# A change to a kernel

A Trainium2 kernel in raw Bass. Each change is traced through the code before it is run; then its result is given, and at the end why.

## The inputs

From the reference program:

~~~python
D_MODEL = 1024
BATCH = 1
SEQ = 256
DEPTH = 2
N_META = 16
N_HEADS = 16
N_KV_HEADS = 4
HEAD_DIM = 64
GQA_GROUP = N_HEADS // N_KV_HEADS
WINDOW = 128
BLOCK = 128
FRONT_PAD = (-N_META) % BLOCK
POOL_WINDOWS = (2, 4, 8, 16)
N_POOL_GROUPS = len(POOL_WINDOWS)
POOL_GROUP_DIM = D_MODEL // 8
POOL_DIM = N_POOL_GROUPS * POOL_GROUP_DIM
Q_DIM = N_HEADS * HEAD_DIM
KV_DIM = N_KV_HEADS * HEAD_DIM
IN_COLS = POOL_DIM + Q_DIM + 2 * KV_DIM + 2 * D_MODEL
SPLITS = [POOL_DIM, POOL_DIM + Q_DIM, POOL_DIM + Q_DIM + KV_DIM,
          POOL_DIM + Q_DIM + 2 * KV_DIM, POOL_DIM + Q_DIM + 2 * KV_DIM + D_MODEL]
D_FF = ((8 * D_MODEL // 3 + 127) // 128) * 128
RMS_EPS = 1e-6
NEG_INF = -1e30
FFN1_PRE, FFN1_POST, MIX_PRE, MIX_POST, FFN2_PRE, FFN2_POST = range(6)
kernel_name = "hybrid_pool_swa_gated_macaron"
_drawn_inputs = setup_inputs
def setup_inputs(seed: int = 0) -> dict:
    key = jax.random.key(seed)
    ks = jax.random.split(key, 13)
    nrm = lambda k, shape, fan_in: jax.random.normal(k, shape, jnp.float32) * (fan_in ** -0.5)
    x = jax.random.normal(ks[0], (BATCH, SEQ, D_MODEL), jnp.float32)
    meta_tokens = jax.random.normal(ks[1], (N_META, D_MODEL), jnp.float32)
    norm_g = 1.0 + 0.05 * jax.random.normal(ks[2], (DEPTH, 6, D_MODEL), jnp.float32)
    ffn_w_in = nrm(ks[3], (DEPTH, 2, D_MODEL, 2 * D_FF), D_MODEL)
    ffn_w_out = nrm(ks[4], (DEPTH, 2, D_FF, D_MODEL), D_FF)
    w_in = nrm(ks[5], (DEPTH, D_MODEL, IN_COLS), D_MODEL)
    pool_w_grp = nrm(ks[6], (DEPTH, N_POOL_GROUPS, POOL_GROUP_DIM, POOL_GROUP_DIM), POOL_GROUP_DIM)
    pool_scale = 1.0 + 0.05 * jax.random.normal(ks[7], (DEPTH, POOL_DIM), jnp.float32)
    w_pool_proj = nrm(ks[8], (DEPTH, POOL_DIM, D_MODEL), POOL_DIM)
    sinks = 0.5 * jax.random.normal(ks[9], (DEPTH, N_HEADS), jnp.float32)
    w_attn_proj = nrm(ks[10], (DEPTH, Q_DIM, D_MODEL), Q_DIM)
    w_o = nrm(ks[11], (DEPTH, D_MODEL, D_MODEL), D_MODEL)
    return {"x": x, "meta_tokens": meta_tokens, "norm_g": norm_g,
            "ffn_w_in": ffn_w_in, "ffn_w_out": ffn_w_out, "w_in": w_in,
            "pool_w_grp": pool_w_grp, "pool_scale": pool_scale,
            "w_pool_proj": w_pool_proj, "sinks": sinks,
            "w_attn_proj": w_attn_proj, "w_o": w_o}
def setup_inputs(seed=0):
    import zlib
    import numpy as np
    out = dict(_drawn_inputs(seed))
    spreads = {}
    factors = {'sinks': 5.523}
    for name, (base, spread) in spreads.items():
        noise = np.random.default_rng([zlib.crc32(name.encode()), seed]).standard_normal(out[name].shape)
        drawn = base * np.exp(spread * noise) if base else spread * noise
        out[name] = __import__('jax').numpy.asarray(drawn.astype(out[name].dtype))
    for name, factor in factors.items():
        out[name] = (out[name] * factor).astype(out[name].dtype)
    return out
~~~

## The kernel

This version passes the check below. Parts that the changes do not touch are left out, as marked.

~~~python
from contextlib import ExitStack
import numpy as np
import concourse.bass as bass
from concourse import mybir
F32 = mybir.dt.float32
F32R = mybir.dt.float32r
ALU = mybir.AluOpType
ACT = mybir.ActivationFunctionType
AX_X = mybir.AxisListType.X
ds = bass.ds
P = 128
D = 1024
SEQ = 256
META = 16
T = META + SEQ
# ... lines 16 to 31 left out
B1, B2 = slice(META, META + P), slice(META + P, T)
# ... lines 33 to 43 left out
PAD = POOL_WINDOWS[-1]
# ... lines 45 to 49 left out
assert N_IN == 22 and sum(OUT_K) == KF and UNITS % RING == 0
# ... lines 51 to 53 left out
F_FFN_IN, F_FFN_OUT = (0, 54), (22, 76)
F_KV, F_Q, F_POOL, F_GATE, F_PP, F_AP, F_WO = 26, 28, 32, 34, 42, 46, 50
FINISHERS = 80
FFN_LAG = 8
TR0 = FFN_LAG - 4
NORMS = 6
# ... lines 60 to 65 stand in the diff
    return n // NORMS * sum(ADDS) + sum(ADDS[:n % NORMS])
def slopes():
    return [2.0 ** (-8.0 * (h + 1) / HEADS) for h in range(HEADS)]
def head_at(i):
    tile, side = divmod(i, 2)
    group, t = divmod(tile, 4)
# ... lines 72 to 75 left out
def unit_k(u):
    for first in U_FFN_OUT:
        if first <= u < first + N_OUT:
            return OUT_K[(u - first) % 4]
# ... lines 80 to 88 left out
def trunk(nc, x, meta_tokens, norm_g, ffn_w_in, ffn_w_out, w_in, pool_w_grp, pool_scale, w_pool_proj,
          sinks, w_attn_proj, w_o, geometry, out):
    with ExitStack() as ctx:
        def sb(name, shape, dt=F32):
            return ctx.enter_context(nc.sbuf_tensor(name, shape, dt))
        def sem(name):
            return ctx.enter_context(nc.semaphore(name))
        raw = sb("raw", [P, RING, KD * UW])
        w_hi = sb("w_hi", [P, RING, KD * UW], F32R)
        w_lo = sb("w_lo", [P, RING, KD * UW], F32R)
        h = sb("h", [P, KD, T])
        x_hi = sb("x_hi", [P, KD, T], F32R)
        x_lo = sb("x_lo", [P, KD, T], F32R)
        y = sb("y", [P, KD, T])
        sq = sb("sq", [P, 2, T])
        acc = sb("acc", [P, T])
        r = sb("r", [P, T])
        tmp = sb("tmp", [P, 2, PAD + T])
        var = sb("var", [P, 4])
        rt = sb("rt", [P, 4])
        half = sb("half", [P, 4])
        root = sb("root", [P, 4])
        first_sums = sb("first_sums", [P, 4])
        near = sb("near", [P, 4])
        gain0 = sb("gain0", [P, 1])
        halved = sb("halved", [P, 4])
        eps = sb("eps", [P, 1])
        sums = sb("sums", [P, 4])
# ... lines 117 to 122 stand in the diff
        g_next = sb("g_next", [P, KD])
        scale_cur = sb("scale_cur", [P, GROUPS])
        sink_all = sb("sink_all", [P, DEPTH * HEADS])
        sink_cur = sb("sink_cur", [P, HEADS])
        minus_sink = sb("minus_sink", [P, HEADS])
        geo = sb("geo", [P, BAND + META + GROUPS * PAD + KD])
# ... lines 129 to 134 left out
        ffn_items = [("hid_hi", [P, KF, T], F32R), ("hid_lo", [P, KF, T], F32R), ("gate_r", [P, 2, T], F32),
                     ("silu", [P, 2, T], F32), ("up_r", [P, 2, T], F32), ("hid_f", [P, 2, T], F32)]
        mix_items = [("kT", [P, 2, T], F32), ("v_tok", [P, 2, KV_DIM], F32), ("v_meta", [META, KV_DIM], F32),
# ... lines 138 to 140 left out
                     ("z_lo", [P, GROUPS, T], F32R), ("o_hi", [P, KD, T], F32R), ("o_lo", [P, KD, T], F32R),
# ... lines 142 to 145 left out
        arena = sb("arena", [P, arena_bytes // 4])
# ... lines 147 to 153 left out
        hid_hi, hid_lo, gate_r, silu, up_r, hid_f = place(ffn_items)
        (kT, v_tok, v_meta, v_pair, gates, pool_u, z_hi, z_lo, o_hi, o_lo, s_buf, pT, pT_meta, s0, stats0,
         stats, w_grp) = place(mix_items)
        h0_scaled = r
        win = tmp
        vT_pair = tmp[:, :, 0:P]
# ... lines 160 to 165 left out
        n_rows = DEPTH * NORMS * KD + DEPTH * GROUPS
# ... lines 167 to 170 left out
        bank = [ctx.enter_context(nc.psum_tensor(f"bank{b}", [P, 512], F32)) for b in range(8)]
        score_bank = (bank[2], bank[3])
        pT_bank, pTm_bank, o_bank, small = bank[4], bank[5], bank[6], bank[7]
        warm = o_bank
        S_SUM, S_BC = 0, 128
# ... lines 176 to 197 left out
        t_ready = sem("t_ready")
        xhi_ready = sem("xhi_ready")
# ... lines 200 to 202 left out
        acc_done = sem("acc_done")
        ssq_done = sem("ssq_done")
        var_ready = sem("var_ready")
        root_done = sem("root_done")
        newton = sem("newton")
        rt_ready = sem("rt_ready")
# ... lines 209 to 214 stand in the diff
        hid_ready = sem("hid_ready")
        v_spread = sem("v_spread")
        v_turned = sem("v_turned")
        v_ready = sem("v_ready")
        s0_done = sem("s0_done")
        s0_step = sem("s0_step")
# ... lines 221 to 265 left out
        def _(sp):
            sp.dma_start(first_rows[0:DEPTH * NORMS * KD, :], norm_g.rearrange("l n (k p) -> (l n k) p", p=P)
# ... lines 268 to 281 left out
            def ffn_loads(l, f):
# ... lines 283 to 296 left out
                if token_major(l, f):
# ... lines 298 to 304 left out
                    load(u0 + N_END, norm_g[l, NORMS - 1:NORMS, :].to_broadcast([P, D]), raw[:, (u0 + N_END) % RING, 0:D])
# ... lines 306 to 347 left out
            for b in range(2):
                for n in range(2):
                    c = slice(n * HALF_D, (n + 1) * HALF_D)
# ... lines 351 to 354 left out
        def _(pe):
            pe.sem_inc(unit_done, RING)
            pe.sem_inc(ssq_done, 2)
            def weights(u, k, mt):
                s = u % RING
                return [w[:, s, k * UW + mt * P:k * UW + (mt + 1) * P] for w in (w_hi, w_lo)]
# ... lines 361 to 368 left out
            def deep_pair(u, l, a_hi, a_lo, operand_ready, t, t0=0):
                unit_split(u, l)
                unit_split(u + 1, l)
                for k in range(KD):
                    operand_ready(k)
                    for c in range(4):
                        if k == 0:
                            tile_free(t + c, l, 4)
                        last = products(bank[c], weights(u + c // 2, k, c % 2), a_hi[:, k, :], a_lo[:, k, :],
                                        k == 0, k == KD - 1, t0)
                        if k == KD - 1:
                            last.then_inc(first_done if c % 2 == 0 else unit_done, 1)
# ... lines 381 to 394 stand in the diff
                            sum_part(q, l, 0)
                        if (k, c) == SPREAD_AT:
                            spread_rms(q, l)
                        w = weights(u + c // 2, k, c % 2)
                        t0 = starts[c // 2]
                        if k < HIGH_FIRST:
                            pe.matmul(bank[banks[c]][:, t0:T], w[0], x_lo[:, k, t0:T], start=False, stop=False)
                            continue
                        last = products(bank[banks[c]], w, x_hi[:, k, :], x_lo[:, k, :], False, k == KD - 1, t0)
                        if k == KD - 1:
                            last.then_inc(first_done if c % 2 == 0 else unit_done, 1)
            def first_pair():
                for c in range(2):
                    for k in range(KD):
# ... lines 409 to 419 left out
                        for mt in range(2):
                            last = products(bank[2 * c + mt], weights(c, k, mt), x_hi[:, k, :], x_lo[:, k, :],
# ... lines 422 to 424 left out
            def unit_tile(u, l, mt, b, nk, a_hi, a_lo, t0=0):
                for k in range(nk):
                    last = products(bank[b], weights(u, k, mt), a_hi[:, k, :], a_lo[:, k, :], k == 0, k == nk - 1, t0)
                last.then_inc(first_done if mt == 0 else unit_done, 1)
            def unit(u, l, t, banks, lag, nk, a_hi, a_lo, more=0, more_t=0, t0=0, between=None, fresh=False):
                unit_split(u, l, more)
                for mt in range(2):
# ... lines 432 to 435 left out
                    unit_tile(u, l, mt, banks[mt], nk, a_hi, a_lo, t0)
            def sum_part(q, l, part):
                n = l * NORMS + q
# ... lines 439 to 442 left out
                elif part == SUM_PARTS[q] - 1:
# ... lines 444 to 447 left out
                for b, (first, size) in enumerate(blocks(q, l)):
                    if 0 < part == SUM_PARTS[q] - 1 and b == 1:
                        pe.wait_ge(sq_done, (n + 1) * KD)
                    last = pe.matmul(small[:, S_SUM + b:S_SUM + b + 1], src[:, first:first + size], ones[:, 0:1],
                                     start=(part == 0 and b == 0), stop=(part == SUM_PARTS[q] - 1),
                                     skip_group_check=True)
                if part == SUM_PARTS[q] - 1:
                    last.then_inc(ssq_done, 1)
# ... lines 456 to 463 stand in the diff
                last.then_inc(bcast_done, 1)
            def x_tile(n, l):
                pe.wait_ge(xlo_ready, l * 4 * KD + n + 1)
            def x_high_tile(n, l):
                pe.wait_ge(xhi_ready, l * 4 * KD + n + 1)
            def ffn(f, l, t0=0):
                u0, tile0 = U_FFN_IN[f], T_FFN_IN[f]
                in_turn = (((4, 5), FFN_LAG), ((2, 3), 4), ((0, 1), FFN_LAG), ((2, 3), 4))
                if l + f == 0:
                    first_pair()
                else:
                    deep_three(u0, l, 4 * f, (0, 3 * KD)[f], (t0, t0, t0), FFN_BANKS)
                for j, (banks, lag) in enumerate(in_turn):
                    if j == 0 and l + f > 0:
                        continue
                    unit(u0 + 2 + j, l, tile0 + 4 + 2 * j, banks, lag, KD, x_hi, x_lo, t0=t0,
                         between=(lambda: spread_rms(4 * f, l)) if j == 0 else None, fresh=j == 1 and l + f > 0)
                with pe.Fori(0, (N_IN - 6) // 4) as i:
                    for j, (banks, lag) in enumerate(in_turn):
                        unit(u0 + 6 + j, l, tile0 + 12 + 2 * j, banks, lag, KD, x_hi, x_lo, i * 4, i * 8, t0)
# ... lines 484 to 486 left out
                for u in range(N_OUT):
# ... lines 488 to 490 left out
                    for mt in range(2):
# ... lines 492 to 495 left out
                        for k in range(OUT_K[j]):
                            kk = OUT_K0[j] + k
                            last = products(bank[2 * pair + mt], weights(u0 + u, k, mt), hid_hi[:, kk, :],
                                            hid_lo[:, kk, :], kk == 0, kk == KF - 1, t0)
                        if mt == 0 and j == 3:
                            last.then_inc(first_done, 1)
                    last.then_inc(unit_done, 1)
                sum_part(4 * f + 1, l, 1)
                sum_part(4 * f + 1, l, 2)
# ... lines 505 to 510 stand in the diff
                if i >= 2:
                    pe.wait_ge(h_tok_ready, i - 1)
                b, half_d = divmod(i, 2)
                for j in range(4):
                    last = pe.transpose(bank[6 + i % 2][:, j * P:(j + 1) * P], h[:, 4 * half_d + j, (B1, B2)[b]], ident[:, :])
                last.then_inc(h_turned, 1)
            def end_out(l):
                u0 = U_FFN_OUT[1]
                for n in range(2):
                    banks = END_BANKS[n]
                    for g, (k0, nk) in enumerate(zip(END_K0, END_K)):
# ... lines 522 to 529 left out
                        def tile(k, b):
                            cols = slice(META + b * P, META + (b + 1) * P)
                            w = [t[:, s, (k - k0) * HALF_D:(k - k0 + 1) * HALF_D] for t in (w_hi, w_lo)]
                            ps = bank[banks[b]]
                            pe.matmul(ps[:, :], hid_hi[:, k, cols], w[0], start=k == 0, stop=False)
                            pe.matmul(ps[:, :], hid_hi[:, k, cols], w[1], start=False, stop=False)
                            return pe.matmul(ps[:, :], hid_lo[:, k, cols], w[0], start=False, stop=k == KF - 1)
# ... lines 537 to 548 left out
            def turn_v(l):
                for j in range(2):
                    for b, blk in enumerate((B1, B2)):
                        pe.transpose(pT_bank[:, b * KV_DIM + j * P:b * KV_DIM + (j + 1) * P], vT[:, j, blk], ident[:, :])
                for j in range(2):
                    pe.transpose(pTm_bank[:, j * P:(j + 1) * P], vT[:, j, 0:P], ident[:, :])
                pe.wait_ge(v_spread, l + 1)
                for j in range(2):
                    last = pe.transpose(pTm_bank[:, KV_DIM + j * P:KV_DIM + (j + 1) * P], vT_pair[:, j, :], ident[:, :])
                last.then_inc(v_turned, 1)
            def rows(i):
                return slice((i % 2) * DH, (i % 2) * DH + DH)
            def scores0(l):
                for i in range(HEADS):
                    last = pe.matmul((o_bank, small)[i % 2][0:META, i // 2 * META:(i // 2 + 1) * META], qT[rows(i), i // 2, 0:META],
# ... lines 564 to 574 left out
            def turn_p(i, l):
# ... lines 576 to 579 left out
                pe.transpose(pT_bank[:, 0:P], s[:, T + META:BAND], ident[:, :])
                pe.transpose(pT_bank[:, P:2 * P], s[:, META:META + P], ident[:, :])
                last = pe.transpose(pT_bank[:, 2 * P:3 * P], s[:, META + P:T], ident[:, :])
                if i % 2 == 1:
                    c = i // 2 % 2 * P
                    last = pe.transpose(pTm_bank[:, 0:P], p_meta[:, c:c + P], ident[:, :])
                last.then_inc(pT_done, 1)
            def attend_meta(l):
# ... lines 588 to 590 left out
                for i in range(HEADS):
                    c = slice(kv_at(i) * DH, (kv_at(i) + 1) * DH)
                    last = pe.matmul(small[rows(i), i // 2 * META:(i // 2 + 1) * META], v_meta[0:META, c],
                                     p0T[0:META, i, 0:META], start=True, stop=True)
                last.then_inc(o_meta_done, 1)
            def attend(n, l):
# ... lines 597 to 602 left out
                v_cols = [slice(kv_at(i) * DH, (kv_at(i) + 1) * DH) for i in pair]
                for i in pair:
                    pe.matmul(o_bank[rows(i), META:T], v_tok[:, 0, v_cols[i % 2]], pT[:, i % 2, 0:2 * P], start=True,
                              stop=False, skip_group_check=True)
                for i in pair:
                    pe.matmul(o_bank[rows(i), META + P:T], v_tok[:, 1, v_cols[i % 2]], pT[:, i % 2, 2 * P:3 * P],
                              start=False, stop=False, skip_group_check=True)
                pe.matmul(o_bank[:, META:T], v_pair[:, n // 4, :], pT_meta[:, n % 2, :], start=False, stop=True,
                          skip_group_check=True).then_inc(o_done, 1)
            def group(g, l):
# ... lines 613 to 618 left out
                pe.matmul(small[:, S_BC:S_BC + T], w_grp[:, g, :], pool_u[:, g, PAD:], start=True, stop=True
                          ).then_inc(grp_done, 1)
            def after_kv(l, t0):
                for n in range(1, 4):
                    unit(U_Q + n, l, T_Q + 2 * n, Q_BANKS[n], (8, 6, 4, 4)[n], KD, x_hi, x_lo, t0=t0, fresh=n == 1)
                    if n == 2:
                        turn_v(l)
                unit(U_POOL, l, T_POOL, (2, 3), 2, KD, x_hi, x_lo)
                if meta_queries(l):
                    scores0(l)
                unit(U_POOL + 1, l, T_POOL + 2, (0, 1), 4, KD, x_hi, x_lo)
                def gate_tile(m):
# ... lines 631 to 633 left out
                    unit_tile(U_GATE + m // 2, l, m % 2, m % 2, KD, x_hi, x_lo, t0)
# ... lines 635 to 664 left out
                for m in range(4):
                    b = 2 * (m % 2)
                    unit(U_AP + m, l, T_AP + 2 * m, (b, b + 1), 4, KD, o_hi, o_lo, t0=t0)
                deep_pair(U_WO, l, x_hi, x_lo, lambda k: x_tile(2 * KD + k, l), t=T_WO, t0=t0)
                unit(U_WO + 2, l, T_WO + 4, (0, 1), 4, KD, x_hi, x_lo, t0=t0)
                unit_split(U_WO + 3, l)
                tile_free(T_WO + 6, l, 4)
                unit_tile(U_WO + 3, l, 0, 2, KD, x_hi, x_lo, t0)
                tile_free(T_WO + 7, l, 4)
                unit_tile(U_WO + 3, l, 1, 3, KD, x_hi, x_lo, t0)
                sum_part(3, l, 0)
                sum_part(3, l, 1)
# ... lines 677 to 682 stand in the diff
                pe.matmul(warm[:, :], ident[:, :], ident[:, :].unsqueeze(1).to_broadcast([P, 4, P]), start=True, stop=True)
            for _ in range(WARM_SHORT):
                pe.matmul(warm[:, 0:2 * P], ident[:, :], ident[:, :].unsqueeze(1).to_broadcast([P, 2, P]), start=True, stop=True)
            pe.wait_ge(inputs_in, 16 * 2)
            for k in range(KD):
                if k == 2:
                    pe.wait_ge(rows_in, 16 * 2)
                    pe.transpose(small[:, 0:n_rows], first_rows, ident[0:n_rows, 0:n_rows]).then_inc(first_T, 1)
# ... lines 691 to 694 left out
                b = bank[k]
                pe.transpose(b[:, 0:META], first_meta[:, k * P:(k + 1) * P], ident[0:META, 0:META])
                pe.transpose(b[:, B1], first_x[:, 0, k * P:(k + 1) * P], ident[:, :])
                pe.transpose(b[:, B2], first_x[:, 1, k * P:(k + 1) * P], ident[:, :]).then_inc(first_T, 1)
            for l in range(DEPTH):
                ffn(0, l)
                deep_three(U_K, l, 2, KD, (0, 0, 0 if l < DEPTH - 1 else META), KVQ_BANKS)
# ... lines 702 to 707 left out
        def _(act):
# ... lines 709 to 715 left out
                last.then_inc(hi_done, 1)
            def square(n, m, src, ready, at):
                act.wait_ge(ready, at)
                if m < 2:
                    act.wait_ge(ssq_done, n + 1)
                else:
# ... lines 722 to 728 stand in the diff
                act.activation(sq[:, 1, cut:T], last_bank[:, cut:T], ACT.Square).then_inc(sq_done, 1)
            def take_root(n):
                act.wait_ge(ssq_done, n + 2)
                act.activation(root[:, 0:3], small[:, S_SUM:S_SUM + 3], ACT.Sqrt, scale=1.0 / D, bias=eps[:, 0:1]
                               ).then_inc(root_done, 1)
            def x_high(columns, h_before, k):
                act.wait_ge(h_ready, h_before + k + 1)
                act.activation(x_hi[:, k, :], h[:, k, :], ACT.Copy, scale=columns[:, k:k + 1]).then_inc(xhi_ready, 1)
            def scale_h0(columns, by):
                act.activation(h0_scaled[:, :], h[:, 0, :], ACT.Copy, scale=columns[:, 0:1])
                act.activation(gain0[:, :], columns[:, 0:1], ACT.Copy, scale=by).then_inc(early_ready, 1)
# ... lines 740 to 751 left out
            def ffn(f, l):
# ... lines 753 to 769 left out
                def out_squares(i):
                    for m in range(2 * i, min(2 * i + 2, KD - 1)):
                        square(l * NORMS + 4 * f + 1, m, y[:, m, :], tile_read,
                               l * TILES + T_FFN_OUT[f] + m + 1 + TR0)
                    if i == 3:
                        scale_h0(g_cur[:, 2 * KD:3 * KD] if f == 0 else g_next, 0.5)
                        last_square(l * NORMS + 4 * f + 1, bank[3], l * UNITS + u0 + N_OUT + RING)
                        take_root(l * NORMS + 4 * f + 1)
# ... lines 778 to 793 left out
            def take_h(i):
                act.wait_ge(h_turned, i + 1)
                b, half_d = divmod(i, 2)
                act.activation(h_tok[:, b, half_d * HALF_D:(half_d + 1) * HALF_D], bank[6 + i % 2][:, :], ACT.Copy
                               ).then_inc(h_tok_ready, 1)
            def square_tok(n, b):
# ... lines 800 to 805 left out
                act.activation(sq_tok, bank[END_BANKS[n][b]][:, :], ACT.Square,
# ... lines 807 to 832 left out
            def take_pT(i, l):
# ... lines 834 to 837 left out
                if i % 2 == 1:
                    if i == 1:
                        act.wait_ge(consts, l + 2)
                    for b in range(2):
                        rows, cols = slice(2 * META * b, 2 * META * (b + 1)), slice(P * b, P * (b + 1))
                        last = act.activation(pT_meta[rows, i // 2 % 2, cols], pTm_bank[rows, 0:P], ACT.Copy)
# ... lines 844 to 847 left out
            def merge_hi(m, l):
                act.wait_ge(merged, l * KD + m + 1)
                act.activation(x_hi[:, m, :], gates[:, m, :], ACT.Copy, scale=0.5).then_inc(xhi_ready, 1)
            act.dma_start(first_meta, meta_tokens).then_inc(inputs_in, 16)
            act.dma_start(first_rows[DEPTH * NORMS * KD:n_rows, :], pool_scale.rearrange("l (g p) -> (l g) p", p=P)
                          ).then_inc(rows_in, 16)
            act.preload_act_table(ACT.Silu)
            def first_h(k):
                act.wait_ge(first_T, k + 1 if k < 2 else k + 2)
                act.activation(h[:, k, :], bank[k][:, 0:T], ACT.Copy).then_inc(first_odd, 1)
            def first_operand(k):
                if k % 2 == 0:
                    act.wait_ge(h_ready, k + 2)
                else:
                    act.wait_ge(first_odd, k // 2 + 1)
                act.activation(x_hi[:, k, :], h[:, k, :], ACT.Copy, scale=g_next[:, k:k + 1]).then_inc(xhi_ready, 1)
# ... lines 864 to 873 left out
            for piece in range(4):
                k = 2 * piece
                first_operand(k)
# ... lines 877 to 886 left out
            act.dma_start(sink_all[:, :], sinks.rearrange("(o l) h -> o (l h)", o=1).to_broadcast([P, DEPTH * HEADS])
# ... lines 888 to 898 left out
            for l in range(DEPTH):
                ffn(0, l)
                act.wait_ge(layer_consts, l + 2)
                pre_norm(l * NORMS + 2, g_cur[:, 2 * KD:3 * KD], l * 3 * KD + KD)
# ... lines 903 to 945 left out
                for m in range(4):
                    square(l * NORMS + 3, m, y[:, m, :], tile_read, l * TILES + T_WO + m + 1 + TR0)
                for m in range(4, 6):
                    square(l * NORMS + 3, m, y[:, m, :], tile_read, l * TILES + T_WO + m + 1 + TR0)
                scale_h0(g_cur[:, 4 * KD:5 * KD], 1.0)
                split_hi(67, l)
                square(l * NORMS + 3, 6, y[:, 6, :], tile_read, l * TILES + T_WO + 6 + 1 + TR0)
                split_hi(68, l)
                last_square(l * NORMS + 3, bank[3], l * UNITS + U_WO + 4 + RING)
                take_root(l * NORMS + 3)
                pre_norm(l * NORMS + 4, g_cur[:, 4 * KD:5 * KD], l * 3 * KD + 2 * KD)
                act.preload_act_table(ACT.Silu)
                ffn(1, l)
                if l < DEPTH - 1:
                    pre_norm(l * NORMS + NORMS, g_next, l * 3 * KD + 3 * KD)
# ... lines 961 to 963 left out
        def _(dve):
# ... lines 965 to 982 left out
            def layer_columns(l):
# ... lines 984 to 987 left out
                scales = DEPTH * NORMS * KD
                dve.tensor_copy(g_cur[:, :], g_all[:, ds(l * (NORMS * KD), NORMS * KD)])
# ... lines 990 to 995 left out
                dve.tensor_scalar(minus_sink[:, :], sink_cur[:, :], -1.0, None, ALU.mult)
                dve.tensor_scalar(half_g[:, :], g_all[:, ds(l * (NORMS * KD) + (NORMS - 1) * KD, KD)], 0.5, None, ALU.mult)
                dve.tensor_copy(g_next[:, :], g_all[:, ds(l * (NORMS * KD) + NORMS * KD, KD)]).then_inc(layer_consts, 1)
                dve.wait_ge(layer_consts, l + 2)
            def mean_square(q, l):
                if l + q == 0:
                    dve.wait_ge(first_sums_done, 3)
                    dve.tensor_scalar(var[:, 0:2], first_sums[:, 0:2], 1.0 / D, EPS, ALU.mult, ALU.add)
                    dve.tensor_scalar(var[0:META, 2:3], first_sums[0:META, 2:3], 1.0 / D, EPS, ALU.mult, ALU.add
                                      ).then_inc(var_ready, 1)
                    return
                dve.wait_ge(ssq_done, l * NORMS + q + 2)
                dve.tensor_scalar(var[:, 0:3], small[:, S_SUM:S_SUM + 3], 1.0 / D, EPS, ALU.mult, ALU.add
                                  ).then_inc(var_ready, 1)
            def post_rms(q, l):
                n = l * 3 + q // 2
                dve.wait_ge(root_done, n + 1)
                dve.tensor_scalar(var[:, 0:3], small[:, S_SUM:S_SUM + 3], 1.0 / D, EPS, ALU.mult, ALU.add)
                dve.reciprocal(near[:, 0:3], root[:, 0:3]).then_inc(newton, 1)
                dve.wait_ge(newton, n * 3 + 1)
                dve.scalar_tensor_tensor(out=halved[:, 0:3], in0=near[:, 0:3], scalar=-0.5, in1=var[:, 0:3], op0=ALU.mult,
                                         op1=ALU.mult).then_inc(newton, 1)
                dve.wait_ge(newton, n * 3 + 2)
                dve.tensor_tensor(halved[:, 0:3], halved[:, 0:3], near[:, 0:3], ALU.mult).then_inc(newton, 1)
                dve.wait_ge(newton, n * 3 + 3)
                dve.scalar_tensor_tensor(out=rt[:, 0:3], in0=halved[:, 0:3], scalar=1.5, in1=near[:, 0:3], op0=ALU.add,
                                         op1=ALU.mult).then_inc(rt_ready, 1)
            def take_rms(q, l):
                dve.wait_ge(bcast_done, l * NORMS + q + 1)
                dve.tensor_copy(r[:, :], small[:, S_BC:S_BC + T]).then_inc(r_ready, 1)
                dve.wait_ge(r_ready, l * 3 + q // 2 + 1)
            def add_square_6(q, l):
                n = l * NORMS + q
                dve.wait_ge(acc_done, adds_to(n) + KD - 3)
                dve.wait_ge(sq_done, n * KD + KD - 1)
                dve.tensor_tensor(acc[:, :], acc[:, :], sq[:, 0, :], ALU.add).then_inc(acc_done, 1)
            def x_low(at, columns, k):
                dve.wait_ge(xhi_ready, at + k + 1)
                dve.scalar_tensor_tensor(out=x_lo[:, k, :], in0=h[:, k, :], scalar=columns[:, k:k + 1],
# ... lines 1035 to 1057 stand in the diff
                normed(2)
                for k in range(2, KD):
                    update(k)
                    x_low(at, columns, k - 1)
                    if k + 1 < KD:
                        normed(k + 1)
                x_low(at, columns, KD - 1)
            def take_gate(f, l, unit, mp=0):
                for j in range(2):
                    tile_done(U_FFN_IN[f] + unit, F_FFN_IN[f] + unit, l, j, mp * 2, mp * 2)
                    dve.wait_ge(silu_done, l * 2 * KF + f * KF + unit + j + 1 + mp * 2)
                    dve.tensor_tensor(gate_r[:, j, :], bank[4 * (unit // 2 % 2) + j][:, 0:T], r[:, :], ALU.mult).then_inc(tile_read, 1)
            def take_up(f, l, unit, mp=0, banks=(2, 3)):
                for j in range(2):
                    tile_done(U_FFN_IN[f] + unit, F_FFN_IN[f] + unit, l, j, mp * 2, mp * 2)
                    dve.wait_ge(hf_ready, l * 2 * KF + f * KF + unit - 1 + j + 1 + mp * 2)
                    dve.tensor_tensor(up_r[:, j, :], bank[banks[j]][:, 0:T], r[:, :], ALU.mult).then_inc(tile_read, 1)
            def ffn(f, l):
# ... lines 1076 to 1079 left out
                else:
                    mean_square(4 * f, l)
                    dve.wait_ge(rt_ready, l * NORMS + 4 * f + 1)
# ... lines 1083 to 1085 left out
                take_up(f, l, 1, banks=FFN_BANKS[2:4] if l + f > 0 else (2, 3))
# ... lines 1087 to 1097 left out
                def take_out(i, between=None):
                    for j in range(2):
# ... lines 1100 to 1102 left out
                        if (i, j) == (3, 1):
                            dve.wait_ge(sq_done, (l * NORMS + 4 * f + 2) * KD)
                        dve.tensor_copy(y[:, 2 * i + j, :], bank[2 * (i % 2) + j][:, 0:T]).then_inc(tile_read, 1)
# ... lines 1106 to 1123 left out
            def take(u, fin, l, banks, how, last_square=None, between=None):
                for j in range(2):
# ... lines 1126 to 1130 left out
                    how(j, bank[banks[j]][:, 0:T]).then_inc(tile_read, 1)
            def spread_v(l):
                dve.wait_ge(tile_read, l * TILES + T_KV + 4 + TR0)
                dve.wait_ge(consts, l + 2)
                for side in range(2):
                    rows = slice(side * DH, (side + 1) * DH)
# ... lines 1137 to 1140 left out
            def take_q(n, l):
                def how(j, ps):
                    c = 2 * n + j
                    if meta_queries(l):
                        dve.scalar_tensor_tensor(out=qT[:, c, 0:META], in0=ps[:, 0:META], scalar=DH ** -0.5,
                                                 in1=r[:, 0:META], op0=ALU.mult, op1=ALU.mult)
                    return dve.scalar_tensor_tensor(out=qT[:, c, META:T], in0=ps[:, META:T], scalar=q_scale[:, c:c + 1],
                                                    in1=r[:, META:T], op0=ALU.mult, op1=ALU.mult)
                take(U_Q + n, F_Q + n, l, Q_BANKS[n], how)
            def take_pool(n, l):
                take(U_POOL + n, F_POOL + n, l, (2 - 2 * n, 3 - 2 * n), lambda j, ps: dve.tensor_tensor(
                    pool_u[:, 2 * n + j, PAD:], ps, r[:, :], ALU.mult))
            def take_gate_tile(m, l):
                tile_done(U_GATE + m // 2, F_GATE + m // 2, l, m % 2)
                dve.tensor_tensor(gates[:, m, :], bank[m % 2][:, 0:T], r[:, :], ALU.mult).then_inc(tile_read, 1)
# ... lines 1156 to 1159 left out
            def softmax0_shift(l):
                dve.wait_ge(s0_done, l + 1)
                dve.wait_ge(consts, l + 2)
                for side in range(2):
                    ps = (o_bank, small)[side][0:META, 0:HEADS // 2 * META].rearrange("p (c k) -> p c k", k=META)
                    last = dve.tensor_tensor(s0[0:META, side::2, 0:META], ps,
                                             causal0.unsqueeze(1).to_broadcast([META, HEADS // 2, META]), ALU.add)
# ... lines 1167 to 1170 left out
                step0(5, l, dve.tensor_tensor(p0, p0, stats0[:, 0, :].unsqueeze(2).to_broadcast([META, HEADS, META]),
                                              ALU.subtract))
            def softmax0_sum(l):
                dve.wait_ge(s0_exp, l + 1)
                step0(6, l, dve.reduce_sum(stats0[:, 3, :], p0, AX_X))
                step0(7, l, dve.tensor_tensor(stats0[:, 3, :], stats0[:, 3, :], stats0[:, 2, :], ALU.add))
            def softmax0_scale(l):
                step0(8, l, dve.reciprocal(stats0[:, 3, :], stats0[:, 3, :]))
                step0(9, l, dve.tensor_tensor(p0, p0, stats0[:, 3, :].unsqueeze(2).to_broadcast([META, HEADS, META]),
                                              ALU.mult))
                step0(10, l, dve.transpose(p0T[:, :, :].rearrange("p h k -> p (h k)"),
                                           s0[:, :, :].rearrange("p h k -> p (h k)")))
            def bias_and_max(i, l):
# ... lines 1184 to 1188 left out
                for b, keys in enumerate((slice(0, T), slice(T, BAND))):
                    last = dve.tensor_tensor_reduce(out=s[:, keys], in0=score_bank[i % 2][:, keys], in1=minus_distance[:, keys],
                                                    scale=-slopes()[head_at(i)], scalar=minus_sink[:, i:i + 1], op0=ALU.add,
                                                    op1=ALU.min, accum_out=st[:, 2 + b:3 + b])
                last.then_inc(biased, 1)
            def invert_sum(i, l):
# ... lines 1195 to 1197 left out
                dve.tensor_tensor(st[:, 4:6], st[:, 4:6], st[:, 6:8], ALU.add).then_inc(den_ready, 1)
                dve.wait_ge(den_ready, n)
                dve.reciprocal(st[:, 0:2], st[:, 4:6]).then_inc(inv_ready, 1)
            def take_o(c, l):
                dve.wait_ge(o_done, l * KD + c + 1)
                dve.tensor_copy(o_hi[:, c, META:T], o_bank[:, META:T]).then_inc(ohi_ready, 1)
                dve.wait_ge(ohi_ready, l * (KD + 1) + c + 1 + (meta_queries(l) and c > META_STEP - 2))
                dve.tensor_tensor(o_lo[:, c, META:T], o_bank[:, META:T], o_hi[:, c, META:T].bitcast(F32), ALU.subtract
                                  ).then_inc(olo_ready, 1)
            def take_o_meta(l):
                ps = small[:, 0:KD * META].rearrange("p (c k) -> p c k", k=META)
                dve.wait_ge(o_meta_done, l + 1)
                dve.tensor_copy(o_hi[:, :, 0:META], ps).then_inc(ohi_ready, 1)
# ... lines 1211 to 1213 left out
            def mix(g, l):
                dve.wait_ge(win_done, l * GROUPS + g + 1)
                dve.scalar_tensor_tensor(out=pool_u[:, g, PAD:], in0=win[:, g % 2, PAD:],
                                         scalar=1.0 / POOL_WINDOWS[g], in1=pool_u[:, g, PAD:],
                                         op0=ALU.mult, op1=ALU.subtract).then_inc(mixed_ready, 1)
            def take_z(g, l):
                dve.wait_ge(grp_done, l * GROUPS + g + 1)
                ps = small[:, S_BC:S_BC + T]
                dve.tensor_scalar(z_hi[:, g, :], ps, scale_cur[:, g:g + 1], None, ALU.mult).then_inc(zhi_ready, 1)
# ... lines 1223 to 1233 left out
            def merge_lo(m, l):
                dve.wait_ge(xhi_ready, l * 4 * KD + 2 * KD + m + 1)
# ... lines 1236 to 1238 left out
            def first_h(k):
                dve.wait_ge(first_T, k + 1 if k < 2 else k + 2)
                dve.tensor_copy(h[:, k, :], bank[k][:, 0:T]).then_inc(h_ready, 2)
# ... lines 1242 to 1252 left out
            dve.tensor_copy(g_next[:, :], small[:, 0:KD]).then_inc(layer_consts, 1)
            first_h(2)
            dve.tensor_copy(g_all[:, :], small[:, 0:n_rows]).then_inc(rows_read, 1)
# ... lines 1256 to 1271 left out
            for l in range(DEPTH):
# ... lines 1273 to 1275 left out
                dve.wait_ge(rt_ready, l * NORMS + 3)
                split_lo(41, l)
                take_rms(2, l)
                take(U_K, F_KV, l, KVQ_BANKS[0:2], lambda j, ps: dve.tensor_tensor(kT[:, j, :], ps, r[:, :], ALU.mult))
                take(U_V, F_KV + 1, l, (2, 3), lambda j, ps: dve.tensor_tensor(vT[:, j, :], ps, r[:, :], ALU.mult))
# ... lines 1281 to 1336 left out
                def take_y(n):
                    b = 2 * (n % 2)
                    take(U_WO + n, F_WO + n, l, (b, b + 1), lambda j, ps: dve.tensor_copy(y[:, 2 * n + j, :], ps),
                         (l * NORMS + 4) * KD if n == 3 else None, split_two_and_root if n == 3 else None)
# ... lines 1341 to 1347 left out
            def times_g(n, b):
                dve.wait_ge(sums_done, 2 * n + b + 1)
                c = slice(n * HALF_D, (n + 1) * HALF_D)
                dve.tensor_tensor(out_sb[:, b, c], bank[END_BANKS[n][b]][:, :], raw[:, G_SLOT, c], ALU.mult
                                  ).then_inc(yg_ready, 1)
            def add_sums(b):
                dve.wait_ge(sums_done, 3 + b)
                dve.tensor_tensor(ssq[:, b:b + 1], sums[:, b:b + 1], sums[:, 2 + b:3 + b], ALU.add).then_inc(ssq_ready, 1)
            def end_rms(b):
                c = slice(b, b + 1)
                dve.wait_ge(ssq_ready, b + 1)
                dve.tensor_scalar(var[:, c], ssq[:, c], 1.0 / D, EPS, ALU.mult, ALU.add)
# ... lines 1360 to 1362 left out
                dve.scalar_tensor_tensor(out=halved[:, c], in0=near[:, c], scalar=-0.25, in1=var[:, c], op0=ALU.mult,
                                         op1=ALU.mult).then_inc(end_step, 1)
                dve.wait_ge(end_step, b * 4 + 2)
                dve.tensor_tensor(halved[:, c], halved[:, c], near[:, c], ALU.mult).then_inc(end_step, 1)
                dve.wait_ge(end_step, b * 4 + 3)
                dve.scalar_tensor_tensor(out=rt[:, c], in0=halved[:, c], scalar=0.75, in1=near[:, c], op0=ALU.add,
                                         op1=ALU.mult).then_inc(end_step, 1)
                dve.wait_ge(end_step, b * 4 + 4)
            def final_sum(n, b):
                c = slice(n * HALF_D, (n + 1) * HALF_D)
                dve.scalar_tensor_tensor(out=out_sb[:, b, c], in0=out_sb[:, b, c], scalar=rt[:, b:b + 1], in1=h_tok[:, b, c],
                                         op0=ALU.mult, op1=ALU.add).then_inc(out_ready, 1)
# ... lines 1375 to 1393 left out
                dve.wait_ge(yg_ready, 4)
                final_sum(0, 1)
                final_sum(1, 1)
            end_out(DEPTH - 1)
        @block.gpsimd
        def _(pool):
# ... lines 1400 to 1405 stand in the diff
            pool.memset(eps[:, :], EPS)
            pool.wait_ge(win_step, 1)
            pool.affine_select(out=ident[:, :], in_=ident[:, :], compare_op=ALU.not_equal, fill=1.0, base=0,
                               pattern=[[-1, P]], channel_multiplier=1).then_inc(consts, 1)
            def add_squares(q, l):
                for m in range(1, ADDS[q] + (0 if q == 3 else 1)):
                    pool.wait_ge(sq_done, (l * NORMS + q) * KD + m + 1)
                    if m == 1:
                        pool.wait_ge(ssq_done, l * NORMS + q + 1)
                        pool.tensor_tensor(acc[:, :], sq[:, 0, :], sq[:, 1, :], ALU.add).then_inc(acc_done, 1)
                    else:
                        pool.wait_ge(acc_done, adds_to(l * NORMS + q) + m - 1)
                        pool.tensor_tensor(acc[:, :], acc[:, :], sq[:, m % 2, :], ALU.add).then_inc(acc_done, 1)
            def inverse_rms(q, l):
                pool.wait_ge(var_ready, l * 3 + q // 2 + 1)
                pool.tensor_tensor(rt[:, 0:3], var[:, 0:3], half[:, 0:3], ALU.pow).then_inc(rt_ready, 1)
            def ffn(f, l):
# ... lines 1423 to 1425 left out
                with pool.Fori(0, KF // 2) as i:
                    for j in range(2):
# ... lines 1428 to 1430 left out
                        pool.tensor_tensor(hid_hi[:, ds(i * 2 + j, 1), :].rearrange("p o t -> p (o t)"), silu[:, j, :],
                                           up_r[:, j, :], ALU.mult).then_inc(hid_hi_ready, 1)
                        pool.tensor_tensor(hid_f[:, j, :], silu[:, j, :], up_r[:, j, :], ALU.mult).then_inc(hf_ready, 1)
                        pool.wait_ge(hid_hi_ready, n + 1)
                        pool.wait_ge(hf_ready, n + 3)
                        pool.tensor_tensor(hid_lo[:, ds(i * 2 + j, 1), :].rearrange("p o t -> p (o t)"), hid_f[:, j, :],
                                           hid_hi[:, ds(i * 2 + j, 1), :].rearrange("p o t -> p (o t)").bitcast(F32),
# ... lines 1438 to 1440 left out
            def window(g, l):
                done = sum(n + 2 for n in range(g))
                src, at = pool_u[:, g, :], 0
                for d in range(g + 1):
# ... lines 1445 to 1447 left out
                    pool.tensor_tensor(dst[:, a:], src[:, a:], src[:, a - lag:PAD + T - lag], ALU.add
# ... lines 1449 to 1451 left out
                pool.tensor_tensor(src[:, PAD:2 * PAD], src[:, PAD:2 * PAD], ramp[:, g, :], ALU.mult
# ... lines 1453 to 1455 left out
            def normalise(i, l):
                s, st = s_buf[:, i % 3, :], stats[:, i % 3, :]
                pool.wait_ge(inv_ready, l * HEADS + i + 1)
                for b, keys in ((1, s[:, 0:T]), (0, s[:, T:BAND])):
                    inv = st[:, 1 - b:2 - b]
                    n, c = keys.shape[1] - META, i // 2 % 2 * P + (2 * b + i % 2) * META
                    pool.tensor_tensor(p_meta[:, c:c + META], keys[:, 0:META], inv.to_broadcast([P, META]), ALU.mult)
                    last = pool.tensor_tensor(keys[:, META:], keys[:, META:], inv.to_broadcast([P, n]), ALU.mult)
                last.then_inc(p_ready, 1)
            for l in range(DEPTH):
# ... lines 1466 to 1481 left out
                for m in range(KD):
                    pool.wait_ge(tile_read, l * TILES + T_AP + m + 1 + TR0)
                    pool.tensor_tensor(gates[:, m, :], gates[:, m, :], gates[:, KD + m, :], ALU.add
                                       ).then_inc(merged, 1)
                add_squares(3, l)
                ffn(1, l)
END_BANKS = ((4, 5), (0, 1))
# ... lines 1489 to 1495 stand in the diff
FFN_BANKS, KVQ_BANKS = (0, 1, 6, 3, 4, 5), (6, 1, 2, 3, 4, 5)
S0_STEPS, S0_SHIFTED = 10, 5
def geometry_table():
    keys = np.arange(T)
    parts = []
    for first, n_keys in ((META + P, T), (META, META + P)):
        d = (first + np.arange(P))[:, None] - keys[None, :n_keys]
# ... lines 1503 to 1525 left out
~~~

## The check

Each version is built for the chip and then run in the instruction-level simulator with its race detector on. The run must end, and the outputs must be finite and agree with the reference within bounds. A version can fail by a data race, a semaphore race, a deadlock, NaN or inf, wrong values, a read of memory that it has not written, or a refusal by the build. The simulator fills memory that was never written with NaN and refuses most reads of bytes that still belong to an earlier tile.

## Change 1, to the kernel above

~~~diff
--- before.py
+++ after.py
@@ -60,6 +60,8 @@
 FIRST_PIECES = (4, 2)
 def blocks(q, l):
     return FIRST_TOKENS if l + q == 0 else LAST_TOKENS if l == DEPTH - 1 and q >= 3 else TOKENS
+def first_columns(n):
+    return blocks(n % NORMS, n // NORMS)[1][0]
 def meta_queries(l):
     return l < DEPTH - 1
 def adds_to(n):
@@ -117,6 +119,7 @@
         ssq = sb("ssq", [P, 2])
         ident = sb("ident", [P, P])
         ones = sb("ones", [P, 1])
+        zeros = sb("zeros", [P, 1], F32R)
         g_all = sb("g_all", [P, DEPTH * NORMS * KD + DEPTH * GROUPS])
         g_cur = sb("g_cur", [P, NORMS * KD])
         half_g = sb("half_g", [P, KD])
@@ -209,6 +212,9 @@
         bcast_done = sem("bcast_done")
         r_ready = sem("r_ready")
         early_ready = sem("early_ready")
+        first_spread = sem("first_spread")
+        t_first = sem("t_first")
+        xhi_first = sem("xhi_first")
         silu_done = sem("silu_done")
         hf_ready = sem("hf_ready")
         hid_hi_ready = sem("hid_hi_ready")
@@ -381,14 +387,26 @@
             def deep_three(u, l, q, x_at, starts, banks):
                 for n in range(3):
                     unit_split(u + n, l)
+                cut = first_columns(l * NORMS + q - 1)
+                def high(c, k, first, end):
+                    w = weights(u + c // 2, k, c % 2)
+                    cols = slice(max(starts[c // 2], first), end)
+                    pe.matmul(bank[banks[c]][:, cols], w[0], x_hi[:, k, cols], start=k == 0 and c >= CUT_TILES, stop=False)
+                    pe.matmul(bank[banks[c]][:, cols], w[1], x_hi[:, k, cols], start=False, stop=False)
                 for k in range(KD):
-                    if k < HIGH_FIRST:
+                    if k == 0:
+                        pe.wait_ge(xhi_first, l * 3 + q // 2)
+                        for c in range(CUT_TILES):
+                            high(c, 0, 0, cut)
+                        x_high_tile(x_at, l)
+                        for c in range(CUT_TILES):
+                            high(c, 0, cut, T)
+                        for c in range(CUT_TILES, 6):
+                            high(c, 0, 0, T)
+                    elif k < HIGH_FIRST:
                         x_high_tile(x_at + k, l)
                         for c in range(6):
-                            w = weights(u + c // 2, k, c % 2)
-                            cols = slice(starts[c // 2], T)
-                            pe.matmul(bank[banks[c]][:, cols], w[0], x_hi[:, k, cols], start=k == 0, stop=False)
-                            pe.matmul(bank[banks[c]][:, cols], w[1], x_hi[:, k, cols], start=False, stop=False)
+                            high(c, k, 0, T)
                     x_tile(x_at + k, l)
                     for c in range(6):
                         if (k, c) == SUM_AT:
@@ -456,8 +474,15 @@
             def keep_dense(n, by):
                 for _ in range(n):
                     pe.matmul(warm[:, 0:SEQ], by[:, 0, META:META + P], by[:, 1, META:T], start=True, stop=True)
+            def open_banks(banks, by):
+                for b in banks[0:CUT_TILES]:
+                    pe.matmul(bank[b][:, 0:T], by[:, 0, META:META + P], zeros[:, 0:1].to_broadcast([P, T]), start=True, stop=False)
             def spread_rms(q, l):
                 pe.wait_ge(rt_ready, l * NORMS + q + 1)
+                if q % 2 == 1:
+                    first, n = blocks(q, l)[0]
+                    pe.transpose(bank[SPREAD_BANKS[q // 2]][:, first:first + n], rt[0:n, 0:1].to_broadcast([n, P]),
+                                 ident[0:n, 0:n]).then_inc(first_spread, 1)
                 for b, (first, n) in enumerate(blocks(q, l)):
                     last = pe.transpose(small[:, S_BC + first:S_BC + first + n], rt[0:n, b:b + 1].to_broadcast([n, P]),
                                         ident[0:n, 0:n])
@@ -505,6 +530,7 @@
                 keep_dense(WARM_RMS, hid_hi)
                 spread_rms(4 * f + 1, l)
                 keep_dense(WARM_X, hid_hi)
+                open_banks((KVQ_BANKS, FFN_BANKS)[f], hid_hi)
             def turn_h(i):
                 if i == 0:
                     pe.wait_ge(h_ready, DEPTH * 3 * KD)
@@ -677,6 +703,7 @@
                 keep_dense(WARM_RMS, o_hi)
                 spread_rms(3, l)
                 keep_dense(WARM_X, o_hi)
+                open_banks(FFN_BANKS, o_hi)
                 ffn(1, l, t0)
             pe.wait_ge(consts, 1)
             for _ in range(WARM_FIRST):
@@ -722,7 +749,7 @@
                     act.wait_ge(acc_done, adds_to(n) + max(1, m - 2))
                 act.activation(sq[:, m % 2, :], src, ACT.Square).then_inc(sq_done, 1)
             def last_square(n, last_bank, used):
-                cut = blocks(n % NORMS, n // NORMS)[1][0]
+                cut = first_columns(n)
                 act.wait_ge(unit_done, used)
                 act.wait_ge(acc_done, adds_to(n) + max(1, KD - 3))
                 act.activation(sq[:, 1, 0:cut], last_bank[:, 0:cut], ACT.Square).then_inc(sq_piece_done, 1)
@@ -1035,23 +1062,34 @@
                                          in1=x_hi[:, k, :].bitcast(F32), op0=ALU.mult, op1=ALU.subtract
                                          ).then_inc(xlo_ready, 1)
             def boundary(n, l, at, columns):
-                def normed(k):
-                    dve.scalar_tensor_tensor(out=tmp[:, k % 2, 0:T], in0=y[:, k, :],
+                spread = small[:, S_BC:S_BC + T]
+                def normed(k, first=0, end=T, by=spread, ready=t_ready):
+                    dve.scalar_tensor_tensor(out=tmp[:, k % 2, first:end], in0=y[:, k, first:end],
                                              scalar=g_cur[:, (2 * n + 1) * KD + k:(2 * n + 1) * KD + k + 1],
-                                             in1=small[:, S_BC:S_BC + T], op0=ALU.mult, op1=ALU.mult
-                                             ).then_inc(t_ready, 1)
+                                             in1=by[:, first:end], op0=ALU.mult, op1=ALU.mult
+                                             ).then_inc(ready, 1)
+                def first_operand(first, end, ready):
+                    dve.scalar_tensor_tensor(out=x_hi[:, 0, first:end], in0=tmp[:, 0, first:end], scalar=gain0[:, 0:1],
+                                             in1=h0_scaled[:, first:end], op0=ALU.mult, op1=ALU.add).then_inc(ready, 1)
                 def update(k):
                     dve.wait_ge(t_ready, l * 3 * KD + n * KD + k + 1)
                     dve.scalar_tensor_tensor(out=h[:, k, :], in0=tmp[:, k % 2, 0:T], scalar=1.0 if n == 1 else 0.5,
                                              in1=h[:, k, :], op0=ALU.mult, op1=ALU.add).then_inc(h_ready, 1)
+                first, size = blocks(2 * n + 1, l)[0]
+                cut = first + size
+                assert cut == first_columns(l * NORMS + 2 * n + 1)
+                dve.wait_ge(first_spread, l * 3 + n + 1)
+                normed(0, first, cut, bank[SPREAD_BANKS[n]], t_first)
                 dve.wait_ge(bcast_done, l * NORMS + 2 * n + 2)
-                normed(0)
+                normed(0, cut, T)
                 dve.wait_ge(early_ready, l * 3 + n + 1)
+                dve.wait_ge(t_first, l * 3 + n + 1)
+                first_operand(first, cut, xhi_first)
                 dve.wait_ge(t_ready, l * 3 * KD + n * KD + 1)
-                dve.scalar_tensor_tensor(out=x_hi[:, 0, :], in0=tmp[:, 0, 0:T], scalar=gain0[:, 0:1], in1=h0_scaled[:, :],
-                                         op0=ALU.mult, op1=ALU.add).then_inc(xhi_ready, 1)
+                first_operand(cut, T, xhi_ready)
                 update(0)
                 normed(1)
+                dve.wait_ge(xhi_first, l * 3 + n + 1)
                 dve.wait_ge(h_ready, l * 3 * KD + KD + n * KD + 1)
                 x_low(at, columns, 0)
                 update(1)
@@ -1400,6 +1438,7 @@
             pool.sem_inc(hf_ready, 2)
             pool.sem_inc(acc_done, ADDS[0])
             pool.memset(ident[:, :], 0.0).then_inc(win_step, 1)
+            pool.memset(zeros[:, :].bitcast(F32), 0.0)
             pool.memset(half[:, :], -0.5)
             pool.memset(var[:, :], 1.0)
             pool.memset(ones[:, :], 1.0)
@@ -1489,7 +1528,9 @@
 G_SLOT = (U_FFN_OUT[1] + N_END) % RING
 Q_BANKS = ((4, 5), (0, 1), (2, 3), (0, 1))
 WARM_FIRST, WARM_SHORT = 2, 1
-WARM_RMS, WARM_X = 10, 14
+WARM_RMS, WARM_X = 10, 7
+CUT_TILES = 3
+SPREAD_BANKS = (0, 2, 2)
 META_STEP = 6
 HIGH_FIRST = 2
 SUM_AT, SPREAD_AT = (6, 2), (7, 2)
~~~

### Trace

1. The diff by hunk.
   - `first_columns(n)` returns the start of block 1 and replaces the expression in `last_square`.
   - `zeros` [P,1] F32R is new, set by a pool memset.
   - Semaphores `first_spread`, `t_first` and `xhi_first` are new.
   - `deep_three` splits k=0: tiles 0..2 take columns up to `cut` after `xhi_first`, the rest after `xhi_ready`. Tiles 0..2 lose their `start`.
   - `open_banks` writes zeros with `start=True` into the first three banks of the next `deep_three`.
   - `spread_rms` with odd q adds a transpose of block 0 into `bank[SPREAD_BANKS[q // 2]]`.
   - `open_banks` is called after each of the three post-norm spreads.
   - `boundary` splits `normed(0)` and the x_hi chunk 0 write in two.
   - Constants: `WARM_X` 14 to 7, `CUT_TILES` 3, `SPREAD_BANKS` (0, 2, 2).

2. Is `zeros` written before PE reads it? The memset follows the ident memset on pool and precedes the `affine_select` that increments `consts`. PE runs `pe.wait_ge(consts, 1)` first. The Trainium skill's TensorE page gives GPSIMD as strict FIFO per Q7 core, and its GPSIMD page says an instruction completes only when all eight cores are done. The `consts` increment therefore comes after each core's share of the memset. `win_step` counts do not move.

3. Are the new semaphore counts right? `spread_rms` is called with odd q = 1, 3 in each layer, and 5 in layer 0.
   - `first_spread` reaches 1, 2, 3 in layer 0 and 4, 5 in layer 1. DVE waits `l*3+n+1`: 1, 2, 3, 4, 5.
   - `t_first` and `xhi_first` rise once per boundary, giving the same numbers.
   - PE waits `xhi_first` at `l*3 + q//2`: q=2,l=0 gives 1; q=4,l=0 gives 2; q=0,l=1 gives 3; q=2,l=1 gives 4; q=4,l=1 gives 5. Each is the boundary just before.
   - `t_ready` and `xhi_ready` still rise once for k=0, on the second piece. Old targets hold. Each new semaphore has one incrementing engine.

4. Is `cut` the same on both sides? PE calls `first_columns(l*NORMS+q-1)`: n = 1, 3, 5, 7, 9. DVE uses `l*NORMS+2*n+1`: 1, 3, 5, 7, 9. Block 0's end is asserted equal. The blocks constants are left out. The last layer with q>=3 uses `LAST_TOKENS`, while n=7 is q=1 and takes `TOKENS`.

5. Do columns below `first` matter in the last layer, n=1? If `first` is META, tmp, and so x_hi chunk 0, are not refreshed in 0:16. `update(0)` and `x_low` read them, but those bytes hold older values: tmp was used as `win` and `vT_pair`, x_hi by `merge_hi`. `mix` waits `win_done` and `merge_lo` waits `xhi_ready`, so DVE is ordered after those writers. PE's `max(starts[c // 2], first)` begins at t0 in `ffn(1, l, t0)`, so useful columns are untouched.

6. Are the spread banks free? At q=1 bank 0 held output tile 4; at q=3 and 5 bank 2 held tile 6. PE waits `rt_ready`. That follows `root_done`, hence `take_root`, which comes after the square of tile 6 that waited `tile_read` past tile 6. All reads of tiles 4 to 6 are therefore complete. Tile 7 sits in bank 3 and is not touched.

7. Are the opened banks free, and distinct from what DVE reads?
   - After q=1: KVQ 6, 1, 2; DVE reads bank 0 and small (7). No overlap.
   - After q=3 and 5: FFN 0, 1, 6; DVE reads bank 2 and 7. No overlap.
   - Banks 0, 1, 2 held tiles 4, 5, 6, read as in step 6. Bank 6 is `warm`, last written by PE itself.
   - Bank 3 may still be copied to y by DVE when PE starts, but it is c=3 in both tuples and is written after `x_high_tile(x_at, l)`. That increment follows the bank 3 copy on DVE, and the bank 3 square is covered by the `sq_done` wait before the copy.

8. Is the spread bank rewritten while DVE reads it? PE passes `xhi_first`, which follows `t_first`, which marks the end of DVE's read. Bank 0 returns only with `Q_BANKS[1]` and bank 2 with `in_turn` j=1, both after `deep_three`.

9. Do the sums stay right? The opening matmul covers 128 partitions and columns 0:272: bits cleared over the bank, zeros written, bits set there. Then 0:128 and 128:272 (or 16:144 and 144:272) add w_hi and w_lo products with `start=False`. The Trainium skill's PSUM page says a write without `first_mm` adds where the bit is set. Tiles 3..5 start on their first matmul, and their second adds. At k=1 all six run full width. The x_lo product for k<2 is still issued. The stationary operand is finite `hid_hi` or `o_hi`, the same slice `keep_dense` read, so zero times it is zero.

10. Could the group check object to pieces of an opened group? Every piece is in the same bank and the same 128 partitions, and no other start enters that bank before the final `stop`. `attend` and `sum_part`, which pass `skip_group_check`, mix partition ranges or issue later stops. In the last layer, after q=3, columns 0:16 are opened but never covered by the stopping matmul. The skill gives `last_mm` no hardware effect; a column-exact builder check would be stricter, and no printed line shows one.

11. Are operands legal? The moving operand is a step-0 F32R view of 272 columns, within one bank's 512. The memset writes through a F32 bitcast, and zero is exact in either form. `normed` reads one PSUM tensor. The new transpose is fp32 with a matching identity.

12. Do DVE's own dependencies hold? The first `first_operand` follows waits on `early_ready` (h0_scaled, gain0) and `t_first`; the second follows `t_ready`. `update(0)` reads both tmp halves after both waits. `x_low(at, columns, 0)` waits `xhi_first` and `xhi_ready`. The earlier overwrite of x_hi chunk 0 follows `first_spread`, which PE issues after all matmuls that used x_hi. PE reading 0:cut beside DVE writing cut:T touches disjoint bytes.

13. Weighing: no fault was followed to a failure. The riskiest access is PE opening bank 2 with zeros after q=1, closed by `pe.wait_ge(rt_ready, ...)` reached through tile 6's `tile_read`. Remaining doubt is a builder rule on the F32R zero operand or on the partial-column group. The forecast is that the version passes.

Verdict before the run: it passes the check (chance of passing: 80 in 100).

### Result

The version passed the check. It also gave the right result on a Trainium2 chip.

## Why change 1 passed

A near version failed with a data race:

~~~text
PsumBankConflict: PSUM bank conflict (core 0): DVE READ(bank7) and the earlier PE WRITE(bank7) both use PSUM bank 7, partitions 0-31, and nothing orders them: the earlier instruction is PE instruction #1637 and engine DVE is only synchronized with PE instructions through #1635.
Prior Instruction I-1756 :  PE Matmult out=[dt.float32@bank7_set+272:[[512, 128], [1, 128]]] in=[dt.float32@ident_set:[[128, 128], [1, 128]], dt.float32@rt_set+2:[[4, 128], [0, 128]]] start_tensor_calc=True stop_tensor_calc=True is_transpose=True tile_size=(128, 128) tile_position=(0, 0)  update:S[bcast_done]++1
[cut]
~~~

From that version to this one (the hunks that bear on the fault; 4 others are left out):

~~~diff
--- before.py
+++ after.py
@@ -391,8 +392,6 @@
                     w = weights(u + c // 2, k, c % 2)
                     cols = slice(max(starts[c // 2], first), end)
-                    pe.matmul(bank[banks[c]][:, cols], w[0], x_hi[:, k, cols], start=k == 0, stop=False,
-                              skip_group_check=True)
-                    pe.matmul(bank[banks[c]][:, cols], w[1], x_hi[:, k, cols], start=False, stop=False,
-                              skip_group_check=True)
+                    pe.matmul(bank[banks[c]][:, cols], w[0], x_hi[:, k, cols], start=k == 0 and c >= CUT_TILES, stop=False)
+                    pe.matmul(bank[banks[c]][:, cols], w[1], x_hi[:, k, cols], start=False, stop=False)
                 for k in range(KD):
                     if k == 0:
@@ -476,11 +475,16 @@
                 for _ in range(n):
                     pe.matmul(warm[:, 0:SEQ], by[:, 0, META:META + P], by[:, 1, META:T], start=True, stop=True)
+            def open_banks(banks, by):
+                for b in banks[0:CUT_TILES]:
+                    pe.matmul(bank[b][:, 0:T], by[:, 0, META:META + P], zeros[:, 0:1].to_broadcast([P, T]), start=True, stop=False)
             def spread_rms(q, l):
                 pe.wait_ge(rt_ready, l * NORMS + q + 1)
+                if q % 2 == 1:
+                    first, n = blocks(q, l)[0]
+                    pe.transpose(bank[SPREAD_BANKS[q // 2]][:, first:first + n], rt[0:n, 0:1].to_broadcast([n, P]),
+                                 ident[0:n, 0:n]).then_inc(first_spread, 1)
                 for b, (first, n) in enumerate(blocks(q, l)):
                     last = pe.transpose(small[:, S_BC + first:S_BC + first + n], rt[0:n, b:b + 1].to_broadcast([n, P]),
                                         ident[0:n, 0:n])
-                    if b == 0 and q % 2 == 1:
-                        last.then_inc(first_spread, 1)
                 last.then_inc(bcast_done, 1)
             def x_tile(n, l):
@@ -1057,8 +1063,9 @@
                                          ).then_inc(xlo_ready, 1)
             def boundary(n, l, at, columns):
-                def normed(k, first=0, end=T, ready=t_ready):
+                spread = small[:, S_BC:S_BC + T]
+                def normed(k, first=0, end=T, by=spread, ready=t_ready):
                     dve.scalar_tensor_tensor(out=tmp[:, k % 2, first:end], in0=y[:, k, first:end],
                                              scalar=g_cur[:, (2 * n + 1) * KD + k:(2 * n + 1) * KD + k + 1],
-                                             in1=small[:, S_BC + first:S_BC + end], op0=ALU.mult, op1=ALU.mult
+                                             in1=by[:, first:end], op0=ALU.mult, op1=ALU.mult
                                              ).then_inc(ready, 1)
                 def first_operand(first, end, ready):
@@ -1069,12 +1076,14 @@
                     dve.scalar_tensor_tensor(out=h[:, k, :], in0=tmp[:, k % 2, 0:T], scalar=1.0 if n == 1 else 0.5,
                                              in1=h[:, k, :], op0=ALU.mult, op1=ALU.add).then_inc(h_ready, 1)
-                cut = first_columns(l * NORMS + 2 * n + 1)
+                first, size = blocks(2 * n + 1, l)[0]
+                cut = first + size
+                assert cut == first_columns(l * NORMS + 2 * n + 1)
                 dve.wait_ge(first_spread, l * 3 + n + 1)
-                normed(0, 0, cut, t_first)
+                normed(0, first, cut, bank[SPREAD_BANKS[n]], t_first)
                 dve.wait_ge(bcast_done, l * NORMS + 2 * n + 2)
                 normed(0, cut, T)
                 dve.wait_ge(early_ready, l * 3 + n + 1)
                 dve.wait_ge(t_first, l * 3 + n + 1)
-                first_operand(0, cut, xhi_first)
+                first_operand(first, cut, xhi_first)
                 dve.wait_ge(t_ready, l * 3 * KD + n * KD + 1)
                 first_operand(cut, T, xhi_ready)
@@ -1519,6 +1529,7 @@
 Q_BANKS = ((4, 5), (0, 1), (2, 3), (0, 1))
 WARM_FIRST, WARM_SHORT = 2, 1
-WARM_RMS, WARM_X = 10, 10
+WARM_RMS, WARM_X = 10, 7
 CUT_TILES = 3
+SPREAD_BANKS = (0, 2, 2)
 META_STEP = 6
 HIGH_FIRST = 2
~~~

The easiest break is DVE starting chunk 0 while PE still spreads the later blocks. The near version put `first_spread` on the block 0 transpose into `small`, and DVE read `small[:, S_BC + first:S_BC + end]` at once. PE went on writing later blocks into bank 7. The message names such a write: output at bank7+272 (128 + 144), input rt+2, so block 2. DVE was synchronized only through #1635, and the write is #1637. The likely DVE read is the first `normed(0, 0, cut, t_first)`.

The passing version writes block 0 into `bank[SPREAD_BANKS[q // 2]]`, bank 0 or 2, and DVE reads it there. `boundary` reads bank 7 only after `bcast_done`, which follows the last transpose. The rule, from the message and the Trainium skill's PSUM page, is that a bank and quadrant is the unit, not the columns.

The near version also gave both k=0 pieces `start=k == 0`. By the same page the second start clears the first piece's bits, so the next product into those columns, w_hi with x_lo at k=0, would overwrite it; that outcome was not run. `open_banks` and `start=k == 0 and c >= CUT_TILES` avoid it here.

The trace in hindsight. The forecast was right. Steps 6 to 8 decide the bank ownership, and step 9 the accumulation. Steps 7 and 8 never say that PE is still writing bank 7 while DVE reads the first piece, the near version's fault. The separation follows from their bank numbers, but step 13 names another access as riskiest.

Step 9 is false in "At k=1 all six run full width": at l=1, q=2, tiles 4 and 5 start at META and run 16:272. Its "0:128" cut rests on the left-out blocks constants; the message fixes only a third block at column 144.

The pass settles step 13's doubts about the F32R zero operand and the partly covered group. The other counts hold: semaphore values 1 to 5, n = 1, 3, 5, 7, 9.

To carry over. When a semaphore is moved earlier so that another engine can read the first piece of a PSUM result, check whether the producer still writes that same bank and quadrant, whatever the columns. If the accumulation is cut into column pieces, check that no second start clears the first piece's bits.
